# A change to a kernel

A Trainium2 kernel in raw Bass for eight cores. Each change is traced through the code before it is run; then its result is given, and at the end why.

## The inputs

From the reference program:

~~~python
D_MODEL = 1024
BATCH = 4
SEQ = 8192
DEPTH = 4
CHUNK = 64
EXPAND = 2
D_MIX = EXPAND * D_MODEL
D_A = D_MIX // 2
D_B = D_MIX - D_A
D_C = D_MIX // 2
D_D = D_MIX - D_C
POOL_WINDOWS = (2, 4, 8, 16)
N_POOL_GROUPS = len(POOL_WINDOWS)
POOL_GROUP = D_A // N_POOL_GROUPS
SHORT_CONV = 3
SGU_BLOCK = 128
SGU_HEADS = 4
SGU_HEAD_DIM = D_C // SGU_HEADS
CONF_CONV = 31
IN_EVEN = 2 * D_A + 4 * D_B
IN_ODD = 3 * D_C + 3 * D_D
N_EVEN = (DEPTH + 1) // 2
N_ODD = DEPTH // 2
DEEPNORM_ALPHA = (2 * DEPTH) ** 0.25
DEEPNORM_BETA = (8 * DEPTH) ** -0.25
LN_EPS = 1e-5
kernel_name = "hybrid_pool_conv_sgu_conformer_deepnorm"
def setup_inputs(seed: int = 0) -> dict:
    key = jax.random.key(seed)
    ks = jax.random.split(key, 20)
    f32 = jnp.float32
    nrm = lambda k, shp, sc: (jax.random.normal(k, shp, f32) * sc).astype(f32)
    return {
        "x": nrm(ks[0], (BATCH, SEQ, D_MODEL), 1.0),
        "ln_g": 1.0 + nrm(ks[1], (DEPTH, D_MODEL), 0.02),
        "ln_b": nrm(ks[2], (DEPTH, D_MODEL), 0.02),
        "w_in_even": nrm(ks[3], (N_EVEN, D_MODEL, IN_EVEN), D_MODEL ** -0.5),
        "w_out_even": nrm(ks[4], (N_EVEN, D_MIX, D_MODEL), DEEPNORM_BETA * D_MIX ** -0.5),
        "pool_w": nrm(ks[5], (N_EVEN, N_POOL_GROUPS, POOL_GROUP, POOL_GROUP), POOL_GROUP ** -0.5),
        "pool_scale": 1.0 + nrm(ks[6], (N_EVEN, D_A), 0.1),
        "sconv_w": nrm(ks[7], (N_EVEN, SHORT_CONV, D_B), SHORT_CONV ** -0.5),
        "sconv_b": nrm(ks[8], (N_EVEN, D_B), 0.02),
        "w_in_odd": nrm(ks[9], (N_ODD, D_MODEL, IN_ODD), D_MODEL ** -0.5),
        "w_out_odd": nrm(ks[10], (N_ODD, D_MIX, D_MODEL), DEEPNORM_BETA * D_MIX ** -0.5),
        "sgu_ln_g": 1.0 + nrm(ks[11], (N_ODD, D_C), 0.02),
        "sgu_ln_b": nrm(ks[12], (N_ODD, D_C), 0.02),
        "sgu_w": nrm(ks[13], (N_ODD, SGU_HEADS, SGU_BLOCK, SGU_BLOCK), SGU_BLOCK ** -0.5),
        "sgu_b": 1.0 + nrm(ks[14], (N_ODD, SGU_HEADS, SGU_BLOCK), 0.01),
        "dconv_w": nrm(ks[15], (N_ODD, CONF_CONV, D_D), CONF_CONV ** -0.5),
        "dconv_b": nrm(ks[16], (N_ODD, D_D), 0.02),
        "dnorm_g": 1.0 + nrm(ks[17], (N_ODD, D_D), 0.02),
        "dnorm_b": nrm(ks[18], (N_ODD, D_D), 0.02),
    }
~~~

## The kernel

This version passes the check below. Parts that the changes do not touch are left out, as marked.

~~~python
import numpy as np
from contextlib import ExitStack
import concourse.bass as bass
import concourse.mybir as mybir
from concourse.bass_utils import run_bass_kernel_spmd
F32 = mybir.dt.float32
BF16 = mybir.dt.bfloat16
AF = mybir.ActivationFunctionType
ALU = mybir.AluOpType
D = 1024
NT = 4096
HIN = 144
ALPHA = float((2 * 4) ** 0.25)
EPS = 1e-5
POOL_W = (2, 4, 8, 16)
STS = [(0, 768), (768, 1664), (1664, 2560), (2560, 3328), (3328, 4096)]
HX = (144, 128, 64, 32)
HO = (128, 128, 32, 0)
HZ = (0, 128, 0, 32)
ZH = 128
NB = (NT + ZH) // 16
WX = 912
WO = 896
FG = (3, 2, 1, 0)
SEQ = [(l, s) for l in range(4) for s in range(len(STS))]
NK = len(SEQ)
# ... lines 27 to 29 left out
    def add(name, n):
        nonlocal pos
        lay[name] = pos
        pos += n
# ... lines 34 to 44 left out
COL, NCOL = col_layout()
def halves(lo, hi):
    m = (lo + hi) // 2
    return [(lo, m), (m, hi)]
def subtiles(s, e, halo):
    out = [(-halo, halo)] if (s == 0 and halo) else []
    return out + [(t, 128) for t in range(s, e, 128)]
def in_subs(l, s):
    a, b = STS[s]
    if l == 0 and s == 0:
        return [(-144, 32), (-128, 128)] + subtiles(a, b, 0)
    return subtiles(a, b, HX[l])
def hc(l, s):
    return HX[l] if s == 0 else 0
def out_subs(l, s):
    a, b = STS[s]
    if l % 2 == 0:
        return [(n, [(0, n, t, 1)]) for (t, n) in subtiles(a, b, HO[l])]
    ho = HO[l] if s == 0 else 0
    W4 = (b - a + ho) // 4
    lst = []
    for c in range(0, 4 * W4, 128):
        segs = []
        p = c
        while p < c + 128:
            f, B = p // W4, p % W4
            m = min(W4 - B, c + 128 - p)
            segs.append((p - c, m, a - ho + 4 * B + f, 4))
            p += m
        lst.append((128, segs))
    return lst
def even_dims(l, s):
    a, e = STS[s]
    n0 = e - a
    hx, ho = (HX[l], HO[l]) if s == 0 else (0, 0)
    return hx + n0, ho + n0, hx - ho, hx
def odd_dims(l, s):
    a, e = STS[s]
    n0 = e - a
    if s == 0:
        return n0 + HZ[l], n0 + HO[l], HZ[l], HO[l]
    return n0, n0, 0, 0
class Sig:
    def __init__(self, name, table, step=1):
        self.name = name
        self.step = step
        self.n = 0
        self.sem = None
        self.values = table.setdefault(name, {})
    def up(self, *key):
        self.n += self.step
        if key:
            self.values[key] = self.n
        return self.step
    def mark(self, *key):
        self.values[key] = self.n
    def at(self, *key):
        return self.values.get(key, 0)
class Eng:
    def __init__(self, e):
        self.e = e
        self.seen = {}
    def wait_ge(self, sig, value):
        if value > self.seen.get(sig.name, 0):
            self.seen[sig.name] = value
            self.e.wait_ge(sig.sem, value)
class Dry:
    def __getattr__(self, name):
        return lambda *a, **k: self
UNITS = [(k, u) for k, (l, s) in enumerate(SEQ) for u in (list(range(8)) + [11, 10, 9, 8] if l % 2 == 0 else list(range(12)))]
class Plan:
    def __init__(self):
        self.ev = []
# ... lines 118 to 123 left out
        self.pace = 1
        self.unit = 0
        self.rb = 0
        self.rslot = {}
# ... lines 128 to 130 left out
    def add(self, *e):
        self.ev.append(e)
    def tload(self, k, idx):
        self.tile_no[k, idx] = len(self.tile_no)
        self.add("Tload", k, idx)
    def give(self, item):
        if item[0] == "cast":
            n = self.ncast
            self.ncast += 1
            self.cast_no[item[1]] = n
            self.add("cast", n, item[1])
            self.made.add(item[1])
        else:
            self.add(*item)
            self.made.add(item)
    def ticks(self, lst, n):
        if lst and n:
            self.add("mark", self.ntick)
            self.ntick += 1
        for _ in range(n):
            if lst:
                self.give(lst.pop(0))
    def tick(self):
        self.ticks(self.urgent, 2)
        n = min(self.pace, self.quota)
        self.quota -= n
        self.ticks(self.bg, n)
    def need(self, names):
        while any(x not in self.made for x in names):
            self.give(self.urgent.pop(0) if self.urgent else self.bg.pop(0))
    def unit_pieces(self, l, u):
        if l % 2 == 0 and u >= 8:
            return [("wsc", l, u, 0), ("wsc", l, u, 1), ("fs", l // 2, u - 8)]
        if l == 0:
            return [("w0", u)]
        return [("wsc", l, u, pc) for pc in range(4)]
    def load_unit(self, j):
        if j >= len(UNITS):
            return
        k, u = UNITS[j]
        l, s = SEQ[k]
        if l == 0 and s == 0 and u < 8:
            self.add("Wcp", j)
            if u + 2 < 8:
# ... lines 175 to 177 left out
        else:
            self.need(self.unit_pieces(l, u))
            self.add("W", j)
    def next_unit(self):
        self.unit += 1
        return self.unit - 1
    def rload(self, k, idx):
        self.rslot[k, idx] = self.rb
        self.rb += 1
        self.add("Rload", k, idx)
    def preload(self, k):
        if k + 1 < NK:
            l, s = SEQ[k + 1]
            for idx in range(min(4, len(in_subs(l, s)))):
                self.tload(k + 1, idx)
    def fuse(self, i, g):
        self.need([("fl", i, 8), ("fl", i, 2 * g), ("fl", i, 2 * g + 1)])
        self.add("fuse", i, g)
        self.made.add(("fs", i, g))
    def lcast(self, l):
        return [("cast", ("wsc", l, u, pc)) for u in range(8 if l % 2 == 0 else 12) for pc in range(4)]
    def ga(self, l):
        return [("cast", ("wsc", l, 8 + j, hf)) for j in FG for hf in range(2)]
    def taps(self, i):
        return [("cast", ("wsc", "taps", i, q)) for q in range(8)]
    def fuse_loads(self, i):
        return [("cast", ("fl", i, 8))] + [("cast", ("fl", i, 2 * g + m2)) for g in FG for m2 in range(2)]
    def even(self, k):
        l, s = SEQ[k]
        for q in range(8):
            if k == 0 and q >= 4:
                self.fuse(0, FG[q - 4])
            if l == 0 and s == 2 and q % 2 == 1:
                self.fuse(1, FG[q // 2])
            if s == 3 and q == 1:
                self.add("oload", l // 2)
            if s == 3 and q == 4:
                self.add("oset", l // 2)
            j = self.next_unit()
# ... lines 217 to 237 left out
    def tap(self, k, q):
        self.need([("wsc", "taps", SEQ[k][0] // 2, q)])
        self.add("tap", k, q)
    def c(self, k, u, qq, j):
        self.add("c", k, u, qq, j)
        if qq == 1:
            self.load_unit(j + 3)
    def odd(self, k):
# ... lines 246 to 290 left out
        for u in range(2):
            j = self.next_unit()
            for c in range(4):
                self.add("g", k, u, c, j)
                if u == 0 and c % 2 == 1:
                    q = 6 + c // 2
                    self.add("czR", k, q - 2)
# ... lines 298 to 300 left out
                    self.add("czW", k, q)
                if u == 1 and c % 2 == 1:
                    self.add("czR", k, 6 + c // 2)
                if u == 1 and c >= 2:
                    self.add("sqr", k, c + 2)
            self.load_unit(j + 3)
            self.ticks(self.urgent, 4)
        self.preload(k)
        for u in range(4):
            j = self.next_unit()
            for qq in range(2):
# ... lines 312 to 321 left out
                else:
                    self.add("step", k, 2 * n - 4)
                    if n < 7:
                        self.add("step", k, 2 * n - 3)
        if k + 1 < NK and SEQ[k + 1][0] % 2 == 1:
            self.tap(k + 1, 0)
            self.tap(k + 1, 1)
    def t_one(self, k, idx):
        self.add("T", k, idx)
        if idx + 4 < len(in_subs(*SEQ[k])):
            self.tload(k, idx + 4)
    def out_one(self, kp, idx):
        subs = out_subs(*SEQ[kp])
        if idx + 2 < len(subs):
            self.rload(kp, idx + 2)
        self.add("o", kp, idx)
        if SEQ[kp][0] % 2 == 1:
            self.ticks(self.bg, 2)
    def build(self):
# ... lines 341 to 345 left out
        for k in range(NK + 1):
# ... lines 347 to 389 left out
            else:
                self.odd(k)
        assert not self.bg and not self.urgent
        return self
def build_program():
    plan = Plan().build()
    table = {}
    emit(Dry(), plan, table, True)
    nc = bass.Bass("TRN2", target_bir_lowering=False, dynamic_dma_scratch_size=8192)
    emit(nc, plan, table, False)
    return nc
class Region:
    def __init__(self, area, off, shape, dt):
        n = 1
        for v in shape:
            n *= v
        size = n * (2 if dt is BF16 else 4)
        self.end = off + -(-size // 256) * 256
        a = area[:, off // 2:(off + size) // 2]
        if dt is F32:
            a = a.bitcast(F32)
        if len(shape) == 2:
            a = a.rearrange("p (a b) -> p a b", a=shape[0])
        self.ap = a
def emit(nc, plan, table, dry):
    real = bass.Bass("TRN2", target_bir_lowering=False, dynamic_dma_scratch_size=8192) if dry else nc
    with ExitStack() as st:
        emit_in(real, plan, table, dry, st)
def emit_in(nc, plan, table, dry, st):
    def dram(name, shape, dt, kind):
        return nc.dram_tensor(name, list(shape), dt, kind=kind).ap()
# ... lines 421 to 439 left out
    xs_b = dram("xs_b", [128 + NT, D], F32, "Internal")
    wu_s = dram("wu_s", [4, 12, 128, 4096], BF16, "Internal")
    wt_s = dram("wt_s", [2, 8, 128, 768], BF16, "Internal")
    zd = dram("zd", [8, 128, 16, NB], BF16, "Internal")
    czd = dram("czd", [8, 128 * WO], BF16, "Internal")
    def sb(name, shape, dt):
        return st.enter_context(nc.sbuf_tensor(name, list(shape), dt))
# ... lines 447 to 460 left out
    Bias = sb("Bias", [128, 8, 128], F32)
    wbuf = sb("wbuf", [128, 3, 8, 512], BF16)
    xb16 = sb("xb16", [128, 4, D], BF16)
    xT = sb("xT", [128, 8, WX], BF16)
# ... lines 465 to 472 left out
    def reg(shape, dt, at=None):
        nonlocal pos
        r = Region(area, pos if at is None else at, shape, dt)
        if at is None:
            pos = r.end
        return r.ap
# ... lines 479 to 482 left out
    dd = [reg([WO], F32, mark + i * 3584) for i in range(3)]
    s1 = [reg([WO], BF16, mark + 10752 + i * 1792) for i in range(2)]
    zp = [reg([16, WO // 16 + 2], BF16) for _ in range(2)]
    cz = [reg([16, WO // 16], BF16) for _ in range(2)]
    th = [reg([512], BF16) for _ in range(2)]
    sgc = [reg([512], BF16) for _ in range(2)]
    t1 = reg([WO], F32)
    t2 = th
    at_sum = pos
    ssum = reg([WO], F32)
    ssq = reg([WO], F32)
    reg([WO], BF16)
    sqb = [reg([WO], BF16, at_sum + i * 1792) for i in range(5)] + [reg([WO], BF16, mark + 14336 + i * 1792) for i in range(3)]
    pos = 0
    fz = reg([8, 1024], BF16)
    fpw = reg([8, 256], BF16)
    fst = reg([8, 256], BF16)
    ez = [reg([2 + WX], BF16) for _ in range(2)]
    hsb = [reg([456], BF16) for _ in range(2)]
    sgb = [reg([456], BF16) for _ in range(2)]
    gm = [reg([WO], BF16) for _ in range(2)]
    X = [reg([16 + WX], F32) for _ in range(2)]
    SA = [reg([16 + WX], F32) for _ in range(2)]
    SB = reg([16 + WX], F32)
    acc = [reg([WO], F32) for _ in range(2)]
    sga = [reg([WO], BF16) for _ in range(2)]
    wsf = reg([512], F32, 0)
    bsg = reg([1024], F32, 2048)
    sgr = reg([512], F32, 6144)
    maskT = reg([128], F32, 8192)
    ps = st.enter_context(nc.psum_tensor("ps", [128, 8 * 512], F32))
    def bank(b):
        return ps[:, b * 512:(b + 1) * 512]
    def col(name, idx=0):
        c = COL[name] + idx
        return colp[:, c:c + 1]
    every = []
    def sig(name, step=1):
        s = Sig(name, table, step)
        if not dry:
            s.sem = st.enter_context(nc.semaphore(name))
        every.append(s)
        return s
    mm = sig("mm_done")
    ac = sig("act_done")
    dv = sig("dve_done")
    po = sig("pool_done")
    c_rep, c_colp, c_corr = (sig(n, 16) for n in ("rep_in", "colp_in", "corr_in"))
    x_in = [sig("x_in%d" % i, 16) for i in range(4)]
    r_in = [sig("r_in%d" % i, 16) for i in range(3)]
    y_out = [sig("y_out%d" % i, 16) for i in range(3)]
    w_in = [sig("w_in%d" % i, 16) for i in range(3)]
    w_f32 = [[sig("w_f32_%d%d" % (i, pc), 16) for pc in range(4)] for i in range(2)]
    w_back = [sig("w_back%d" % i, 16) for i in range(3)]
    cast = [sig("cast%d" % i, 16) for i in range(8)]
    fused = sig("fused_out", 16)
    taps_in = [sig("taps_in%d" % i, 16) for i in range(2)]
    z_out = [sig("z_out%d" % i, 16) for i in range(2)]
    z_in = [sig("z_in%d" % i, 16) for i in range(2)]
    cz_out = [sig("cz_out%d" % i, 16) for i in range(2)]
    cz_in = [sig("cz_in%d" % i, 16) for i in range(2)]
    set_in = [sig("set_in%d" % i, 16) for i in range(4)]
    lng_in, lnb_in = sig("lng_in", 16), sig("lnb_in", 16)
    x_of = [(xin, HIN), (xs_a, 128), (xs_b, 128), (xs_a, 128)]
    y_of = [(xs_a, 128), (xs_b, 128), (xs_a, 128), (out, 0)]
    tile_of = {n: key for key, n in plan.tile_no.items()}
    rows_of = {n: key for key, n in plan.rslot.items()}
    banks = table.setdefault("banks", {})
    def casted(name):
        n = plan.cast_no[name]
        return cast[n % 8], cast[n % 8].at(n)
    def stores_of(k):
        n = len(out_subs(*SEQ[k]))
        return [(y_out[plan.rslot[k, idx] % 3], ("y", k, idx)) for idx in range(n - 3, n)]
    def tile_rows(k, idx):
        l, s = SEQ[k]
        t0, n = in_subs(l, s)[idx]
        t, off = x_of[l]
        a = t[t0 + off:t0 + off + n, :]
        return a.rearrange("(i t) d -> i t d", i=32) if l % 2 else a.rearrange("(t i) d -> i t d", i=32)
    def phase_rows(k, idx, f):
        l, s = SEQ[k]
        t0, n = in_subs(l, s)[idx]
        t, off = x_of[l]
        return t[t0 + off:t0 + off + n, :].rearrange("(b f) d -> f b d", f=4)[f, :, :]
    def seg_rows(t, off, seg):
        _, m, t0, step = seg
        r = t0 + off
        if step == 1:
            return t[r:r + m, :]
        f = r % 4
        return t[r - f:r - f + 4 * m, :].rearrange("(b f) d -> f b d", f=4)[f, :, :]
    def kq_order(l):
        if l % 2 == 0:
            return list(range(8, 16)) + [6, 7, 4, 5, 2, 3, 0, 1]
        return list(range(6)) + list(range(8, 14)) + [6, 7, 14, 15]
    def tensor(e):
        pe = Eng(e)
        ring = 0
        held = set()
        owner = [None] * 8
        early = {}
        tiles = {}
        def take(by, *key):
            nonlocal ring
            while ring % 8 in held:
                ring += 1
            b = ring % 8
            ring += 1
            if owner[b]:
                pe.wait_ge(owner[b][0], owner[b][0].at(*owner[b][1]))
            owner[b] = (by, key)
            banks[key] = b
            return b
        def proj(key, by, slot, c0, cols):
            b = take(by, *key)
            for kc in range(8):
                a = cols(kc)
                n = a.free_size() if len(a.shape) == 2 else a.shape[1] * a.shape[2] * a.shape[3]
                i = e.matmul(bank(b)[:, 0:n], lhsT=wbuf[:, slot, kc, c0:c0 + 128], rhs=a, start=kc == 0, stop=kc == 7)
            i.then_inc(mm.sem, mm.up(*key))
        def flat(lo, hi):
            return lambda kc: xT[:, kc, lo:hi]
        def phased(k, fh):
            Wz, Wo, _, _ = odd_dims(*SEQ[k])
            h = Wz - Wo
            return lambda kc: xT[:, kc, h:h + Wo].rearrange("p (c f b) -> p f c b", f=4, b=32)[:, 2 * fh:2 * fh + 2, :, :]
        def unit_ready(k, j):
            l, _ = SEQ[k]
            if j < 8:
                pe.wait_ge(po, po.at("wcp", j, 3))
            else:
                pe.wait_ge(w_in[j % 3], w_in[j % 3].at("w", j))
            pe.wait_ge(dv, dv.at("T", k, len(in_subs(*SEQ[k])) - 1))
        def out_products(kp, idx, ks, first, last):
            l, _ = SEQ[kp]
            subs = out_subs(*SEQ[kp])
            n = subs[idx][0]
            c0 = sum(m[0] for m in subs[:idx])
            for h in range(2):
                b = early[kp, idx][h]
                for kq in ks:
                    if l == 0:
                        by = po if kq % 2 == 0 else ac
                        pe.wait_ge(by, by.at("wo0", kq))
                    else:
                        pe.wait_ge(*casted(("wout", l, kq)))
                    pe.wait_ge(dv, dv.at("cc", kp, kq))
                    i = e.matmul(bank(b)[0:n, 0:512], lhsT=concat[:, kq, c0:c0 + n], rhs=wout[:, kq, h * 512:(h + 1) * 512], start=kq == first, stop=kq == last)
                if ks[-1] == last:
                    i.then_inc(mm.sem, mm.up("o", kp, idx, h))
        for ev in plan.ev:
            what = ev[0]
            if what == "v":
                _, k, idx, j0, j1 = ev
                l, s = SEQ[k]
                c0 = in_subs(l, s)[idx][0] - STS[s][0] + hc(l, s)
                bs = [take(ac, "v", k, idx, gg) for gg in range(2)]
                for gg, j in enumerate((j0, j1)):
                    pe.wait_ge(w_in[j % 3], w_in[j % 3].at("w", j))
                    pe.wait_ge(dv, dv.at("T", k, idx))
                    for kc in range(8):
                        i = e.matmul(bank(bs[gg])[:, 0:512], lhsT=xT[:, kc, c0:c0 + 128], rhs=wbuf[:, j % 3, kc, :], start=kc == 0, stop=kc == 7)
                    i.then_inc(mm.sem, mm.up("v", k, idx, gg))
            elif what == "vend":
                _, k, j0, j1 = ev
                mm.mark("unit", j0)
                mm.mark("unit", j1)
            elif what == "oe":
                _, kp, idx = ev
                early[kp, idx] = [take(dv, "o", kp, idx, h) for h in range(2)]
                held.update(early[kp, idx])
                out_products(kp, idx, list(range(8)), 0, 15)
            elif what == "o":
                _, kp, idx = ev
                order = kq_order(SEQ[kp][0])
                ks = order
                if (kp, idx) in early:
                    ks = order[8:]
                else:
                    early[kp, idx] = [take(dv, "o", kp, idx, h) for h in range(2)]
                out_products(kp, idx, ks, order[0], order[15])
                held.difference_update(early[kp, idx])
            elif what == "b1":
                _, k, q, j = ev
                Wx, _, _, _ = even_dims(*SEQ[k])
                unit_ready(k, j)
                for hi_, (lo, hi) in enumerate(halves(0, Wx)):
                    proj(("h", k, q, hi_), ac, j % 3, 0, flat(lo, hi))
                    proj(("C", k, q, hi_), dv, j % 3, 128, flat(lo, hi))
            elif what == "b2":
                _, k, q, j = ev
                _, Wo, ox, _ = even_dims(*SEQ[k])
                for hi_, (lo, hi) in enumerate(halves(0, Wo)):
                    proj(("gb", k, q, hi_), ac, j % 3, 256, flat(ox + lo, ox + hi))
                    proj(("B", k, q, hi_), dv, j % 3, 384, flat(ox + lo, ox + hi))
                mm.mark("unit", j)
            elif what == "a":
                _, k, g, j = ev
                Wx, Wo, ox, _ = even_dims(*SEQ[k])
                unit_ready(k, j)
                for qq in range(2):
                    for hi_, (lo, hi) in enumerate(halves(0, Wx)):
                        proj(("xa", k, g, qq, hi_), ac, j % 3, qq * 128, flat(lo, hi))
                for qq in range(2):
                    for hi_, (lo, hi) in enumerate(halves(0, Wo)):
                        proj(("ga", k, g, qq, hi_), ac, j % 3, 256 + qq * 128, flat(ox + lo, ox + hi))
                mm.mark("unit", j)
            elif what == "fuse":
                _, i_, g = ev
                pe.wait_ge(*casted(("fl", i_, 8)))
                for k2 in range(2):
                    pe.wait_ge(*casted(("fl", i_, 2 * g + k2)))
                for kc in range(8):
                    b = take(dv if kc % 2 else ac, "fuse", i_, g, kc)
# ... lines 698 to 700 left out
            elif what == "oset":
                _, i_ = ev
                pe.wait_ge(dv, dv.at("mask", i_))
                pe.wait_ge(po, po.at("ones"))
                for n in (1, 2):
                    pe.wait_ge(set_in[n], set_in[n].at("set", i_))
                for q in range(8):
                    hd = q // 2
# ... lines 709 to 711 left out
                    i.then_inc(mm.sem, mm.up("bias", i_, q))
                pe.wait_ge(c_colp, c_colp.at("colp"))
                b = take(dv, "dbm", i_)
                for q in range(8):
                    i = e.matmul(bank(b)[:, 0:1], lhsT=onesF[:], rhs=col("db%d" % i_, q), start=q == 0, stop=q == 7)
                i.then_inc(mm.sem, mm.up("dbm", i_))
            elif what == "d":
# ... lines 719 to 725 left out
                for fh in range(2):
                    proj(("th", k, q, fh), ac, j % 3, qq * 256, phased(k, fh))
                    proj(("z", k, q, fh), dv, j % 3, qq * 256 + 128, phased(k, fh))
                mm.mark("unit", j)
            elif what == "g":
                _, k, u, c, j = ev
                unit_ready(k, j)
                for fh in range(2):
                    proj(("gd", k, u * 4 + c, fh), ac, j % 3, c * 128, phased(k, fh))
                mm.mark("unit", j)
            elif what == "c":
                _, k, u, qq, j = ev
# ... lines 738 to 747 left out
                n0 = len(in_subs(*SEQ[k])) - nch
                pe.wait_ge(ac, ac.at("v", k, n0 + nch - 1, 1))
                pe.wait_ge(dv, dv.at("mask", SEQ[k][0] // 2))
                for c in range(nch):
                    i = e.matmul(bank(bs[c // 4])[:, (c % 4) * 128:(c % 4) * 128 + 128], lhsT=vn[:, c, q * 128:(q + 1) * 128], rhs=wsT[:, u, :], start=True, stop=True)
                i.then_inc(mm.sem, mm.up("sgu", k, q))
                for fh in range(2):
                    proj(("u", k, q, fh), dv, j % 3, qq * 256 + 128, phased(k, fh))
                mm.mark("unit", j)
            elif what == "cv":
                _, k, q = ev
                _, Wo, _, _ = odd_dims(*SEQ[k])
                Bc = Wo // 16
                pe.wait_ge(z_in[q % 2], z_in[q % 2].at("z", k, q))
                if k == SEQ.index((1, 0)):
                    pe.wait_ge(po, po.at("zpad", k, q % 2))
                pe.wait_ge(dv, dv.at("exp", k, q))
                for gp in range(2):
                    b = take(ac, "cz", k, q, gp)
                    for g8 in range(8):
                        g = gp * 8 + g8
                        for d in range(3):
                            i = e.matmul(bank(b)[:, g8 * Bc:(g8 + 1) * Bc], lhsT=wc[q % 2][:, g * 3 + d, :], rhs=zp[q % 2][:, g, 2 - d:2 - d + Bc], start=d == 0, stop=d == 2)
                    i.then_inc(mm.sem, mm.up("cz", k, q, gp))
                mm.mark("cv", k, q)
            elif what == "stat":
                _, k = ev
                _, Wo, _, _ = odd_dims(*SEQ[k])
                H = Wo // 2
                for h in range(2):
                    b1 = take(ac, "mean", k, h)
                    b2 = take(dv, "var", k, h)
                    for q in range(8):
                        pe.wait_ge(cz_in[q % 2], cz_in[q % 2].at("cz", k, q))
                        i = e.matmul(bank(b1)[:, 0:H], lhsT=onesB, rhs=concat[:, 8 + q, h * H:(h + 1) * H], start=q == 0, stop=q == 7)
                    i.then_inc(mm.sem, mm.up("mean", k, h))
                    pe.wait_ge(ac, ac.at("sq", k, 7))
                    for q in range(8):
                        i = e.matmul(bank(b2)[:, 0:H], lhsT=onesB, rhs=sqb[q][:, h * H:(h + 1) * H], start=q == 0, stop=q == 7)
                    i.then_inc(mm.sem, mm.up("var", k, h))
    def scalar(e):
        act = Eng(e)
        nth = 0
        th_free = [None, None]
        act.wait_ge(c_colp, c_colp.at("colp"))
        for ev in plan.ev:
            what = ev[0]
            if what == "v":
                _, k, idx, _, _ = ev
                l, s = SEQ[k]
                vi = (in_subs(l, s)[idx][0] - STS[s][0]) // 128 + (1 if s == 0 and HX[l] == 128 else 0)
                slot = stat_slot("v", k, idx)
                act.wait_ge(po, po.at("vnm", k, idx))
                for gg in range(2):
                    act.wait_ge(mm, mm.at("v", k, idx, gg))
                    e.activation(out=vn[:, vi, gg * 512:(gg + 1) * 512], in_=bank(banks["v", k, idx, gg]), func=AF.Identity,
                                 scale=mvt[:, slot, 2:3], bias=mvt[:, slot, 3:4]).then_inc(ac.sem, ac.up("v", k, idx, gg))
            elif what == "o":
                _, kp, idx = ev
                n = out_subs(*SEQ[kp])[idx][0]
                slot = stat_slot("o", kp, idx)
                a = rbuf[0:n, plan.rslot[kp, idx] % 3, :]
                act.wait_ge(dv, dv.at("on", kp, idx))
                act.wait_ge(po, po.at("ors", kp, idx))
                e.activation(out=a, in_=a, func=AF.Copy, scale=mvt[0:n, slot, 2:3]).then_inc(ac.sem, ac.up("oa", kp, idx))
            elif what == "wo0" and ev[1] % 2:
                kq = ev[1]
                act.wait_ge(r_in[kq % 3], r_in[kq % 3].at("wo0", kq))
                act.wait_ge(po, po.at("wcp", 7, 3))
                e.activation(out=wout[:, kq, :], in_=rbuf[:, kq % 3, :], func=AF.Copy).then_inc(ac.sem, ac.up("wo0", kq))
            elif what == "b1":
                _, k, q, _ = ev
                l, s = SEQ[k]
                Wx, _, _, hx = even_dims(l, s)
                z = ez[q % 2]
                if s > 0:
                    act.wait_ge(dv, dv.at("cc", k, 8 + q - 2) if q >= 2 else dv.at("cc", k - 1, 8 + q + 6))
                    act.wait_ge(ac, ac.at("zh", k - 1, q))
                    e.activation(out=z[:, 0:2], in_=zh[:, q, :], func=AF.Copy).then_inc(ac.sem, ac.up("z0", k, q))
                for hi_, (lo, hi) in enumerate(halves(0, Wx)):
                    act.wait_ge(mm, mm.at("h", k, q, hi_))
                    if q > 0:
                        act.wait_ge(dv, dv.at("C", k, q - 1, hi_))
                    elif k > 0:
                        act.wait_ge(dv, dv.at("blockend", k - 1))
                    e.activation(out=hsb[hi_][:, 0:hi - lo], in_=bank(banks["h", k, q, hi_])[:, 0:hi - lo], func=AF.Copy).then_inc(ac.sem, ac.up("h", k, q, hi_))
                act.wait_ge(dv, dv.at("z", k, q))
                e.activation(out=zh[:, q, :], in_=z[:, Wx:Wx + 2], func=AF.Copy).then_inc(ac.sem, ac.up("zh", k, q))
            elif what == "conv3":
                _, k, q = ev
                l, s = SEQ[k]
                i_ = l // 2
                _, Wo, ox, _ = even_dims(l, s)
                act.wait_ge(dv, dv.at("z", k, q))
                if s > 0:
                    act.wait_ge(ac, ac.at("z0", k, q))
                if q >= 2:
                    act.wait_ge(dv, dv.at("cc", k, 8 + q - 2))
                e.activation(out=acc[q % 2][:, 0:Wo], in_=ez[q % 2][:, 2 + ox:2 + ox + Wo], func=AF.Identity,
                             scale=col("cw%d" % i_, 16 + q), bias=col("cb%d" % i_, q)).then_inc(ac.sem, ac.up("acc", k, q))
            elif what == "b2":
                _, k, q, _ = ev
                _, Wo, _, _ = even_dims(*SEQ[k])
                for hi_, (lo, hi) in enumerate(halves(0, Wo)):
                    act.wait_ge(mm, mm.at("gb", k, q, hi_))
                    if q > 0:
                        act.wait_ge(dv, dv.at("B", k, q - 1, hi_))
                    e.activation(out=sgb[hi_][:, 0:hi - lo], in_=bank(banks["gb", k, q, hi_])[:, 0:hi - lo], func=AF.Silu).then_inc(ac.sem, ac.up("gb", k, q, hi_))
            elif what == "a":
                _, k, g, _ = ev
                l, s = SEQ[k]
                Wx, Wo, _, hx = even_dims(l, s)
                for qq in range(2):
                    q = 2 * g + qq
                    if g < 3:
                        act.wait_ge(dv, dv.at("pl", k, 2 * (g + 1) + qq))
                    if s > 0:
                        act.wait_ge(ac, ac.at("hist", k - 1, q))
                        e.activation(out=X[qq][:, 0:16], in_=hist[:, q, :], func=AF.Copy).then_inc(ac.sem, ac.up("x0", k, q))
                    for hi_, (lo, hi) in enumerate(halves(0, Wx)):
                        act.wait_ge(mm, mm.at("xa", k, g, qq, hi_))
                        e.activation(out=X[qq][:, 16 + lo:16 + hi], in_=bank(banks["xa", k, g, qq, hi_])[:, 0:hi - lo], func=AF.Copy).then_inc(ac.sem, ac.up("xa", k, g, qq, hi_))
# ... lines 870 to 877 left out
            elif what == "fuse":
                _, i_, g = ev
                if (i_, g) != (0, 3):
                    act.wait_ge(fused, fused.at(i_, g + 1) if g < 3 else fused.at(0, 0))
                for kc in range(0, 8, 2):
                    act.wait_ge(mm, mm.at("fuse", i_, g, kc))
# ... lines 884 to 937 left out
            elif what == "fin1":
                k = ev[1]
                _, Wo, _, _ = odd_dims(*SEQ[k])
                H = Wo // 2
# ... lines 942 to 964 left out
    nstat = {}
    for ev in plan.ev:
        if ev[0] in ("v", "o"):
            nstat[ev[0:3]] = len(nstat)
    stat_at = {n: key for key, n in nstat.items()}
    def stat_slot(*key):
        return nstat[key] % 4
    def vector(e):
# ... lines 973 to 988 left out
        for ev in plan.ev:
# ... lines 990 to 992 left out
            elif what == "T":
# ... lines 994 to 996 left out
                c0 = t0 - STS[s][0] + hc(l, s)
                sl = plan.tile_no[k, idx] % 4
                dve.wait_ge(x_in[sl], x_in[sl].at("x", k, idx))
                if idx == 0 and k > 0:
                    dve.wait_ge(mm, mm.at("unit", unit_end[k - 1]))
                if k == 0 and idx == 1:
                    dve.wait_ge(dv, dv.n)
                e.transpose(out=xT[:, :, c0:c0 + n].rearrange("p k (t i) -> p t k i", i=32),
# ... lines 1005 to 1008 left out
            elif what == "o":
# ... lines 1010 to 1012 left out
                slot = stat_slot("o", kp, idx)
                rb = plan.rslot[kp, idx] % 3
                dve.wait_ge(r_in[rb], r_in[rb].at("r", kp, idx))
                for h in range(2):
# ... lines 1017 to 1024 left out
            elif what == "b1":
# ... lines 1026 to 1037 left out
                for hi_, (lo, hi) in enumerate(halves(0, Wx)):
                    dve.wait_ge(mm, mm.at("C", k, q, hi_))
                    dve.wait_ge(ac, ac.at("h", k, q, hi_))
                    e.tensor_tensor(out=z[:, 2 + lo:2 + hi], in0=bank(banks["C", k, q, hi_])[:, 0:hi - lo], in1=hsb[hi_][:, 0:hi - lo], op=ALU.mult).then_inc(dv.sem, dv.up("C", k, q, hi_))
                if s == 0 and l == 2:
                    dve.wait_ge(dv, dv.n)
                    e.tensor_scalar(out=z[:, 2:2 + hx], in0=z[:, 2:2 + hx], scalar1=col("flag"), scalar2=None, op0=ALU.mult).then_inc(dv.sem, dv.up())
# ... lines 1045 to 1063 left out
            elif what == "a":
# ... lines 1065 to 1071 left out
                for qq in range(2):
# ... lines 1073 to 1075 left out
                    if g < 3:
                        dve.wait_ge(dv, dv.at("cc", k, 2 * (g + 1) + qq))
                    if s == 0 and l == 2:
                        dve.wait_ge(ac, ac.at("hist", k, q))
                        e.tensor_scalar(out=x[:, 16:16 + hx], in0=x[:, 16:16 + hx], scalar1=col("flag"), scalar2=None, op0=ALU.mult).then_inc(dv.sem, dv.up())
# ... lines 1081 to 1104 left out
            elif what == "fuse":
                _, i_, g = ev
                if (i_, g) != (0, 3):
                    dve.wait_ge(fused, fused.at(i_, g + 1) if g < 3 else fused.at(0, 0))
                for kc in range(1, 8, 2):
                    dve.wait_ge(mm, mm.at("fuse", i_, g, kc))
# ... lines 1111 to 1177 left out
            elif what == "fin1":
                k = ev[1]
                _, Wo, _, _ = odd_dims(*SEQ[k])
                H = Wo // 2
# ... lines 1182 to 1191 left out
            elif what == "step":
# ... lines 1193 to 1205 left out
                if c == 10:
                    dv.mark("blockend", k)
    unit_end = {UNITS[j][0]: j for j in range(len(UNITS))}
    th_slot = {}
    for ev in plan.ev:
        if ev[0] == "d":
            Wz, Wo, _, _ = odd_dims(*SEQ[ev[1]])
            for part in ([2] if Wz > Wo else []) + [0, 1]:
                th_slot["z", ev[1], ev[2], part] = len(th_slot) % 2
    def gpsimd(e):
# ... lines 1216 to 1218 left out
        e.memset(smalls[:, 1:2], EPS).then_inc(po.sem, po.up("ones"))
        for ev in plan.ev:
            what = ev[0]
            if what == "Tload":
                _, k, idx = ev
                l, s = SEQ[k]
                _, n = in_subs(l, s)[idx]
                g = plan.tile_no[k, idx]
                if g >= 4:
                    pool.wait_ge(dv, dv.at("T", *tile_of[g - 4]))
# ... lines 1229 to 1231 left out
                for q in range(4):
                    if l % 2 and n == 32:
                        for f in range(4):
                            e.dma_start(out=xb16[q * 32 + f * 8:q * 32 + f * 8 + 8, g % 4, 0:256],
# ... lines 1236 to 1241 left out
            elif what == "cast":
                _, n, name = ev
                c = cast[n % 8]
                if name[1] == "taps":
                    o = wt_s[name[2], name[3]]
                    i = taps_d[name[2], name[3]]
                elif name[0] == "wsc":
                    _, l, u, pc = name
                    if l % 2 == 0 and u >= 8:
                        o = wu_s[l, u].rearrange("p (k n) -> p k n", k=8)[:, pc * 4:(pc + 1) * 4, 256:512]
                        i = wGA_d[l // 2, u - 8].rearrange("p (k n) -> p k n", k=8)[:, pc * 4:(pc + 1) * 4, :]
                    else:
                        o = wu_s[l, u][:, pc * 1024:(pc + 1) * 1024]
                        i = (wO_d if l % 2 else wB_d)[l // 2, u][:, pc * 1024:(pc + 1) * 1024]
                elif name[0] == "wout":
# ... lines 1257 to 1270 left out
            elif what == "Wcp":
                j = ev[1]
                if j >= 3:
                    pool.wait_ge(mm, mm.at("unit", j - 3))
                    pool.wait_ge(w_back[j % 3], w_back[j % 3].at(j - 3))
                f = wout[:, (j % 2) * 8:(j % 2) * 8 + 8, :].bitcast(F32).rearrange("p a b -> p (a b)")
                o = wbuf[:, j % 3, :, :].rearrange("p k n -> p (k n)")
                for pc in range(4):
                    sl = slice(pc * 1024, (pc + 1) * 1024)
                    pool.wait_ge(w_f32[j % 2][pc], w_f32[j % 2][pc].at(j))
                    e.tensor_copy(out=o[:, sl], in_=f[:, sl]).then_inc(po.sem, po.up("wcp", j, pc))
            elif what == "wo0" and ev[1] % 2 == 0:
                kq = ev[1]
                pool.wait_ge(r_in[kq % 3], r_in[kq % 3].at("wo0", kq))
# ... lines 1285 to 1294 left out
            elif what == "o":
# ... lines 1296 to 1298 left out
                slot = stat_slot("o", kp, idx)
                rb = plan.rslot[kp, idx] % 3
                pool.wait_ge(dv, dv.at("stats", "o", kp, idx))
                e.tensor_tensor(out=mvt[0:n, slot, 2:3], in0=mvt[0:n, slot, 1:2], in1=smalls[0:n, 0:1], op=ALU.pow).then_inc(po.sem, po.up("ors", kp, idx))
# ... lines 1303 to 1320 left out
                    pool.wait_ge(dv, dv.at("dc", k, c))
                    e.tensor_tensor(out=a, in0=a, in1=ssq[:, 0:Wo], op=ALU.mult).then_inc(po.sem, po.up("dd", k, c))
    def sync(e):
        sp = Eng(e)
        e.dma_start(out=rep8[:], in_=rep_d).then_inc(c_rep.sem, c_rep.up("rep"))
        e.dma_start(out=colp[:], in_=colpack_d).then_inc(c_colp.sem, c_colp.up("colp"))
        e.dma_start(out=corr[:].rearrange("p g t -> p (g t)"), in_=corr_d).then_inc(c_corr.sem, c_corr.up("corr"))
        for ev in plan.ev:
            what = ev[0]
            if what == "Rload":
                _, kp, idx = ev
                l = SEQ[kp][0]
                n, segs = out_subs(*SEQ[kp])[idx]
                g = plan.rslot[kp, idx]
                if g >= 3:
                    y = y_out[g % 3]
                    sp.wait_ge(y, y.at("y", *rows_of[g - 3]))
                else:
                    for kq in (13, 14, 15):
                        by = po if kq % 2 == 0 else ac
                        sp.wait_ge(by, by.at("wo0", kq))
                if l > 0:
                    for y, key in stores_of(kp - 5):
                        sp.wait_ge(y, y.at(*key))
                src, off = x_of[l]
                r = r_in[g % 3]
                for sg in segs:
                    e.dma_start(out=rbuf[sg[0]:sg[0] + sg[1], g % 3, :], in_=seg_rows(src, off, sg)).then_inc(r.sem, r.up("r", kp, idx))
            elif what == "wo0":
                kq = ev[1]
                if kq >= 3:
                    by = po if (kq - 3) % 2 == 0 else ac
                    sp.wait_ge(by, by.at("wo0", kq - 3))
                r = r_in[kq % 3]
                e.dma_start(out=rbuf[:, kq % 3, :], in_=wout_d[0][:, kq * 1024:(kq + 1) * 1024]).then_inc(r.sem, r.up("wo0", kq))
            elif what == "Wstage":
                u = ev[1]
                f = wout[:, (u % 2) * 8:(u % 2) * 8 + 8, :].bitcast(F32).rearrange("p a b -> p (a b)")
                for pc in range(4):
                    sl = slice(pc * 1024, (pc + 1) * 1024)
                    if u >= 2:
                        sp.wait_ge(po, po.at("wcp", u - 2, pc))
                    if u == 1:
                        sp.wait_ge(x_in[2], x_in[2].at("x", 0, 2))
                    c = w_f32[u % 2][pc]
                    e.dma_start(out=f[:, sl], in_=wB_d[0, u][:, sl]).then_inc(c.sem, c.up(u))
            elif what == "Wback":
                j = ev[1]
                sp.wait_ge(po, po.at("wcp", j, 3))
                c = w_back[j % 3]
                e.dma_start(out=wu_s[0, j], in_=wbuf[:, j % 3, :, :].rearrange("p k n -> p (k n)")).then_inc(c.sem, c.up(j))
            elif what == "W":
                j = ev[1]
                k, u = UNITS[j]
                l, _ = SEQ[k]
                for name in plan.unit_pieces(l, u):
                    if name[0] == "wsc":
                        sp.wait_ge(*casted(name))
                    elif name[0] == "fs":
                        sp.wait_ge(fused, fused.at(*name[1:]))
                    else:
                        sp.wait_ge(w_back[u % 3], w_back[u % 3].at(u))
                sp.wait_ge(mm, mm.at("unit", j - 3))
                if j - 3 < 8:
                    sp.wait_ge(w_back[j % 3], w_back[j % 3].at(j - 3))
                if j >= 11:
                    sp.wait_ge(w_in[j % 3], w_in[j % 3].at("w", j - 3))
                c = w_in[j % 3]
                e.dma_start(out=wbuf[:, j % 3, :, :].rearrange("p k n -> p (k n)"), in_=wu_s[l, u]).then_inc(c.sem, c.up("w", j))
            elif what == "fuse":
                _, i_, g = ev
                sp.wait_ge(ac, ac.at("fuse", i_, g, 6))
                sp.wait_ge(dv, dv.at("fuse", i_, g, 7))
                e.dma_start(out=wu_s[2 * i_, 8 + g].rearrange("p (k n) -> p k n", k=8)[:, :, 0:256], in_=fst).then_inc(fused.sem, fused.up(i_, g))
            elif what == "oload":
                i_ = ev[1]
                sp.wait_ge(dv, dv.at("blockend", SEQ.index((2 * i_, 3)) - 1))
                sp.wait_ge(mm, mm.at("fuse", 1, 0, 7))
                o = (wsf, bsg, sgr[0:1, :], maskT)
                i = (wsT_d[i_], sgb_d[i_:i_ + 1, :].partition_broadcast(128), sgub_d[i_:i_ + 1, :], maskT_d)
                for n in range(4):
                    e.dma_start(out=o[n], in_=i[n]).then_inc(set_in[n].sem, set_in[n].up("set", i_))
            elif what == "lnload":
                l = ev[1]
                if l > 0:
                    kp = SEQ.index((l, 0)) - 1
                    last = len(out_subs(*SEQ[kp])) - 1
                    sp.wait_ge(dv, dv.at("on", kp, last))
                    sp.wait_ge(po, po.at("ob", kp, last))
                e.dma_start(out=lng[:], in_=lng_d[l:l + 1, :].partition_broadcast(128)).then_inc(lng_in.sem, lng_in.up(l))
                e.dma_start(out=lnb[:], in_=lnb_d[l:l + 1, :].partition_broadcast(128)).then_inc(lnb_in.sem, lnb_in.up(l))
            elif what == "tap":
                _, k, q = ev
                i_ = SEQ[k][0] // 2
                sp.wait_ge(*casted(("wsc", "taps", i_, q)))
                if q >= 2:
                    sp.wait_ge(dv, dv.at("exp", k, q - 2))
                elif SEQ[k][1] > 0:
                    sp.wait_ge(dv, dv.at("exp", k - 1, q + 6))
                c = taps_in[q % 2]
                sp.wait_ge(c, c.n)
                e.dma_start(out=wtap[:, q % 2, :], in_=wt_s[i_, q]).then_inc(c.sem, c.up("tap", k, q))
            elif what == "d":
                _, k, q, _ = ev
                l, s = SEQ[k]
                Wz, _, hz, _ = odd_dims(l, s)
                b0 = (STS[s][0] - hz + ZH) // 16
                sp.wait_ge(dv, dv.at("zq", k, q))
                c = z_out[q % 2]
                sp.wait_ge(c, c.n)
                e.dma_start(out=zd[q, :, :, b0:b0 + Wz // 16], in_=concat[:, 8 + q, 0:Wz].rearrange("p (f b) -> p f b", f=16)).then_inc(c.sem, c.up("z", k, q))
            elif what == "zR":
                _, k, q = ev
                l, s = SEQ[k]
                _, Wo, _, ho = odd_dims(l, s)
                Bc = Wo // 16
                b0 = (STS[s][0] - ho + ZH) // 16
                p0 = 2 if b0 < 2 else 0
                sp.wait_ge(z_out[q % 2], z_out[q % 2].at("z", k, q))
# ... lines 1440 to 1478 left out
_CACHE = {}
def _get_program():
    if "nc" not in _CACHE:
        _CACHE["nc"] = build_program()
    return _CACHE["nc"]
def _unit(w, cols):
    sub = w[:, cols]
    n = sub.shape[1]
    return np.ascontiguousarray(sub.reshape(4, 8, 32, n).transpose(0, 2, 1, 3)).reshape(128, 8 * n)
# ... lines 1488 to 1492 left out
    def blk(base, q):
        return base + q * 128 + np.arange(128)
# ... lines 1495 to 1526 left out
    def cols8(v):
        return np.asarray(v, f).reshape(8, 128).T
# ... lines 1529 to 1560 left out
def kernel(**inputs):
    nc = _get_program()
    maps = prepare_inputs(**inputs)
    res = run_bass_kernel_spmd(nc, maps, core_ids=list(range(8)))
    outp = np.empty((4, 8192, D), np.float32)
    for c in range(8):
        b, hf = c // 2, c % 2
        outp[b, hf * NT:(hf + 1) * NT] = res.results[c]["out"]
    return outp
~~~

## The check

Each version is built for the chip and then run in the instruction-level simulator with its race detector on. The run must end, and the outputs must be finite and agree with the reference within bounds. A version can fail by a data race, a semaphore race, a deadlock, NaN or inf, wrong values, a read of memory that it has not written, or a refusal by the build. The simulator fills memory that was never written with NaN and refuses most reads of bytes that still belong to an earlier tile.

## Change 1, to the kernel above

~~~diff
--- before.py
+++ after.py
@@ -531,7 +531,8 @@
     x_in = [sig("x_in%d" % i, 16) for i in range(4)]
     r_in = [sig("r_in%d" % i, 16) for i in range(3)]
     y_out = [sig("y_out%d" % i, 16) for i in range(3)]
-    w_in = [sig("w_in%d" % i, 16) for i in range(3)]
+    w_in_sp = [sig("w_in_sp%d" % i, 16) for i in range(3)]
+    w_in_act = [sig("w_in_act%d" % i, 16) for i in range(3)]
     w_f32 = [[sig("w_f32_%d%d" % (i, pc), 16) for pc in range(4)] for i in range(2)]
     w_back = [sig("w_back%d" % i, 16) for i in range(3)]
     cast = [sig("cast%d" % i, 16) for i in range(8)]
@@ -551,6 +552,8 @@
     def casted(name):
         n = plan.cast_no[name]
         return cast[n % 8], cast[n % 8].at(n)
+    def w_in(j):
+        return (w_in_act if UNITS[j][0] > 0 else w_in_sp)[j % 3]
     def stores_of(k):
         n = len(out_subs(*SEQ[k]))
         return [(y_out[plan.rslot[k, idx] % 3], ("y", k, idx)) for idx in range(n - 3, n)]
@@ -612,7 +615,7 @@
             if j < 8:
                 pe.wait_ge(po, po.at("wcp", j, 3))
             else:
-                pe.wait_ge(w_in[j % 3], w_in[j % 3].at("w", j))
+                pe.wait_ge(w_in(j), w_in(j).at("w", j))
             pe.wait_ge(dv, dv.at("T", k, len(in_subs(*SEQ[k])) - 1))
         def out_products(kp, idx, ks, first, last):
             l, _ = SEQ[kp]
@@ -639,7 +642,7 @@
                 c0 = in_subs(l, s)[idx][0] - STS[s][0] + hc(l, s)
                 bs = [take(ac, "v", k, idx, gg) for gg in range(2)]
                 for gg, j in enumerate((j0, j1)):
-                    pe.wait_ge(w_in[j % 3], w_in[j % 3].at("w", j))
+                    pe.wait_ge(w_in(j), w_in(j).at("w", j))
                     pe.wait_ge(dv, dv.at("T", k, idx))
                     for kc in range(8):
                         i = e.matmul(bank(bs[gg])[:, 0:512], lhsT=xT[:, kc, c0:c0 + 128], rhs=wbuf[:, j % 3, kc, :], start=kc == 0, stop=kc == 7)
@@ -815,6 +818,24 @@
                 act.wait_ge(r_in[kq % 3], r_in[kq % 3].at("wo0", kq))
                 act.wait_ge(po, po.at("wcp", 7, 3))
                 e.activation(out=wout[:, kq, :], in_=rbuf[:, kq % 3, :], func=AF.Copy).then_inc(ac.sem, ac.up("wo0", kq))
+            elif what == "W" and UNITS[ev[1]][0] > 0:
+                j = ev[1]
+                k, u = UNITS[j]
+                l, _ = SEQ[k]
+                for name in plan.unit_pieces(l, u):
+                    if name[0] == "wsc":
+                        act.wait_ge(*casted(name))
+                    elif name[0] == "fs":
+                        act.wait_ge(fused, fused.at(*name[1:]))
+                    else:
+                        act.wait_ge(w_back[u % 3], w_back[u % 3].at(u))
+                act.wait_ge(mm, mm.at("unit", j - 3))
+                if j - 3 < 8:
+                    act.wait_ge(w_back[j % 3], w_back[j % 3].at(j - 3))
+                if j >= 11:
+                    act.wait_ge(w_in(j - 3), w_in(j - 3).at("w", j - 3))
+                c = w_in(j)
+                e.dma_start(out=wbuf[:, j % 3, :, :].rearrange("p k n -> p (k n)"), in_=wu_s[l, u]).then_inc(c.sem, c.up("w", j))
             elif what == "b1":
                 _, k, q, _ = ev
                 l, s = SEQ[k]
@@ -1369,7 +1390,7 @@
                 sp.wait_ge(po, po.at("wcp", j, 3))
                 c = w_back[j % 3]
                 e.dma_start(out=wu_s[0, j], in_=wbuf[:, j % 3, :, :].rearrange("p k n -> p (k n)")).then_inc(c.sem, c.up(j))
-            elif what == "W":
+            elif what == "W" and UNITS[ev[1]][0] == 0:
                 j = ev[1]
                 k, u = UNITS[j]
                 l, _ = SEQ[k]
@@ -1384,8 +1405,8 @@
                 if j - 3 < 8:
                     sp.wait_ge(w_back[j % 3], w_back[j % 3].at(j - 3))
                 if j >= 11:
-                    sp.wait_ge(w_in[j % 3], w_in[j % 3].at("w", j - 3))
-                c = w_in[j % 3]
+                    sp.wait_ge(w_in(j - 3), w_in(j - 3).at("w", j - 3))
+                c = w_in(j)
                 e.dma_start(out=wbuf[:, j % 3, :, :].rearrange("p k n -> p (k n)"), in_=wu_s[l, u]).then_inc(c.sem, c.up("w", j))
             elif what == "fuse":
                 _, i_, g = ev
~~~

### Trace

1. The diff, hunk by hunk.
- `w_in` (three sigs) becomes `w_in_sp` and `w_in_act`, three each, step 16.
- `def w_in(j)` picks the list by `UNITS[j][0] > 0`, then `j % 3`.
- `unit_ready` and the PE `"v"` branch wait on `w_in(j)`.
- `scalar` gains a `"W"` branch for k > 0: waits on casts, `fused`, `w_back`, `mm` and `w_in(j - 3)`, then a DMA of `wu_s[l, u]` into `wbuf` slot `j % 3`.
- `sync` keeps `"W"` for k == 0, with the new names.

2. Which j goes where? `UNITS` gives each k twelve units, so j = 0..11 belong to k = 0. Of these, u < 8 at l = 0, s = 0 take `Wcp`, and j = 8..11 (u = 11, 10, 9, 8) take `"W"` on SP. From j = 12 to j = 239 every load goes to ACT. The conditions `> 0` and `== 0` are complementary, so each W event is issued once. In the `scalar` chain the branch sits among tests on other event names, and no printed earlier branch takes `"W"`.

3. Counter bookkeeping. `w_in_sp0..2` get `up` only in `sync`, `w_in_act0..2` only in `scalar`. Slots: j = 8 → sp2 at 16, 9 → sp0 at 16, 10 → sp1 at 16, 11 → sp2 at 32. On ACT, 12 → act0 at 16, 13 → act1 at 16, 15 → act0 at 32. A middle trip, j = 120: slot 0, the 37th load (12, 15, …, 120), value 592. Last, j = 239: slot 2, loads 14 to 239, 76 of them, value 1216. Would a single shared Sig have gone wrong? Its n would be advanced by two functions in separate passes, out of step with run order; the split names avoid this. The dry pass fills `table`, so PE finds values from both lists. The semaphore count rises by three to about sixty, against the 256 on the core, of which some are reserved.

4. Can a wait be met by a different increment? The skill's DMA page warns that two DMAs in flight on one semaphore can fill each other's count. DMA j + 3 on act(j % 3) is issued only after `act.wait_ge(mm, mm.at("unit", j))` and `act.wait_ge(w_in(j), ...)` in its own terms, so load j is complete and PE has already passed its wait for it. One DMA is in flight per semaphore.

5. The handover from SP to ACT. j = 12 writes slot 0, last written by j = 9 on SP and read by PE in unit 9. The new branch waits on `mm.at("unit", 9)` and, since 12 >= 11, on `w_in(9)`, which is `w_in_sp[0]` at 16. Both the read and the old write are ordered. Likewise 13 waits on sp1 at 16 and 14 on sp2 at 32. `j - 3 < 8` never holds on ACT (9 is the least), and the older `Wback` read of the slot was already awaited by SP for j = 8, 9, 10 before overwriting. The handover is sound.

6. The DRAM source. `wu_s[0, 0..7]` is written by `Wback`; for j = 12, u = 0, ACT waits `w_back[0].at(0)` = 16. Could u = 3's increments fill that? `Wcp` for 3 waits `w_back[0].at(0)` before filling the buffer, and `Wback` 3 waits `wcp` 3, so the first increment is complete. For later layers the pieces are casts: ACT waits `casted(name)` itself, and for fused units `fused.at(l // 2, u - 8)`. `fused` stores are serialised by the evacuators' waits before `fst` is rewritten. `seen` belongs to each `Eng`, so ACT issues its own waits and inherits nothing from SP. The cast reuse guard is partly in left-out lines; its issue is untouched by the diff.

7. Does ACT block on something that needs later ACT work? At W(j) it waits for `mm` at unit j - 3. In the printed order, `self.add("g", ...)` four times precedes `self.load_unit(j + 3)`; `c` loads only after qq == 1. So the matmuls of unit j - 3 stand before W in the plan. Those matmuls wait in `take` for banks given out eight takes before, whose ACT evacuations belong to events at or before the same point: `"g"`, `"b1"`, `"b2"`, `"a"` evacuate at the same event. ACT processes that event before W.
Example: j = 12 follows unit 9 (u = 10, g = 2). PE's `"a"` takes eight banks for xa and ga, ACT's `"a"` copies the xa banks, then the ga lines are left out; W comes after. No cycle among the printed lines. For `"v"`, `vend` sets the mark to the last `v` matmul; the position of its load is in left-out lines of `odd`.

8. The other waits of W from ACT. `need` puts the cast events before `self.add("W", j)`, so Pool reaches them from earlier plan positions. `fuse` is also earlier, and SP's store for it waits on `ac.at("fuse", i_, g, 6)`, already emitted by ACT's own branch. `w_back` needs only SP and Pool work of k = 0. No dependency points to an ACT event after W.

9. What did SP lose? Formerly later SP events stood behind `mm.at("unit", j - 3)`. Do any lean on it?
- `Rload` waits on `y_out` of g - 3, and on `stores_of(kp - 5)`.
- `oload` waits on `blockend` and `mm.at("fuse", 1, 0, 7)`.
- `lnload` waits on `on` and `ob`.
- `d` waits on `zq` and its own `z_out`.
- `fuse` waits on `ac` and `dv`.

10. One gap deserves care: `tap` for l = 3, s = 0, q = 0 and 1 has no `exp` wait, since `SEQ[k][1]` is 0. The old readers are `exp` of (1, 4), q = 6 and 7. Is SP still ordered after them? PE's `cv` waits `dv.at("exp", k, q)`; the output products of (1, 4) follow from those results through `cc`; its rows are stored on `y_out`; and the layer 2 `Rload`s on SP wait on those `y_out` values, g - 3 earlier. They precede the layer 3 taps in the plan. The same chain orders layer 3's `zd` writes after layer 1's `zR` reads, since `cv` waits `z_in`. So this order survives without W.

11. `zR` and later sync lines (1440 to 1478) are partly left out; whether a wait there leaned on W cannot be told. `seen` does the right thing for explicit waits: a wait that W's larger `mm` value used to suppress is now emitted.

12. Legality. ACT may issue a plain copy by hardware descriptor generation, per the skill's DMA page. Shapes match: 128 rows of 4096 bf16, one 8 KiB run per partition, the same dtype on both sides. No new memory. The ACT queue issues asynchronously, and readers wait on the full completion count, not on queue order.

13. Weighing. The riskiest new access is the first ACT write into `wbuf` slot 0 at j = 12, closed by `act.wait_ge(mm, mm.at("unit", j - 3))` with `act.wait_ge(w_in(j - 3), ...)`. A blocked ACT queue is the next risk, closed by the plan order of step 7. No fault was found; what remains is an unseen use of the old list or an unseen order on SP. The forecast is that the version passes, perhaps at a different speed.

Verdict before the run: it passes the check (chance of passing: 86 in 100).

### Result

The version passed the check. It also gave the right result on a Trainium2 chip.

## Why change 1 passed

A near version deadlocked:

~~~text
DeadlockException: Deadlock detected!
simulate(): machine quiescent with 5 timeline(s) still parked — deadlock:
  Core 0: ACT waits for PE, PE waits for ACT.
  Core 0: ACT is stuck at I-27337 (EventSemaphore, just before kernel.py:887): mm_done (Sem100) is 96 and must be >= 97. PE I-737 (Matmult, kernel.py:602) would add 1, but comes 9 instructions after I-728, where PE is stuck; 2433 more instructions would add to it.
  Core 0: PE is stuck at I-728 (EventSemaphore, just before kernel.py:602): w_in2 (Sem119) is 16 and must be >= 1232. ACT I-27449 (DMACopy, kernel.py:835) would add 16, but comes 112 instructions after I-27337, where ACT is stuck; 76 more instructions would add to it.
[cut]
~~~

From that version to this one:

~~~diff
--- before.py
+++ after.py
@@ -532,5 +532,6 @@
     r_in = [sig("r_in%d" % i, 16) for i in range(3)]
     y_out = [sig("y_out%d" % i, 16) for i in range(3)]
-    w_in = [sig("w_in%d" % i, 16) for i in range(3)]
+    w_in_sp = [sig("w_in_sp%d" % i, 16) for i in range(3)]
+    w_in_act = [sig("w_in_act%d" % i, 16) for i in range(3)]
     w_f32 = [[sig("w_f32_%d%d" % (i, pc), 16) for pc in range(4)] for i in range(2)]
     w_back = [sig("w_back%d" % i, 16) for i in range(3)]
@@ -552,4 +553,6 @@
         n = plan.cast_no[name]
         return cast[n % 8], cast[n % 8].at(n)
+    def w_in(j):
+        return (w_in_act if UNITS[j][0] > 0 else w_in_sp)[j % 3]
     def stores_of(k):
         n = len(out_subs(*SEQ[k]))
@@ -613,5 +616,5 @@
                 pe.wait_ge(po, po.at("wcp", j, 3))
             else:
-                pe.wait_ge(w_in[j % 3], w_in[j % 3].at("w", j))
+                pe.wait_ge(w_in(j), w_in(j).at("w", j))
             pe.wait_ge(dv, dv.at("T", k, len(in_subs(*SEQ[k])) - 1))
         def out_products(kp, idx, ks, first, last):
@@ -640,5 +643,5 @@
                 bs = [take(ac, "v", k, idx, gg) for gg in range(2)]
                 for gg, j in enumerate((j0, j1)):
-                    pe.wait_ge(w_in[j % 3], w_in[j % 3].at("w", j))
+                    pe.wait_ge(w_in(j), w_in(j).at("w", j))
                     pe.wait_ge(dv, dv.at("T", k, idx))
                     for kc in range(8):
@@ -831,6 +834,6 @@
                     act.wait_ge(w_back[j % 3], w_back[j % 3].at(j - 3))
                 if j >= 11:
-                    act.wait_ge(w_in[j % 3], w_in[j % 3].at("w", j - 3))
-                c = w_in[j % 3]
+                    act.wait_ge(w_in(j - 3), w_in(j - 3).at("w", j - 3))
+                c = w_in(j)
                 e.dma_start(out=wbuf[:, j % 3, :, :].rearrange("p k n -> p (k n)"), in_=wu_s[l, u]).then_inc(c.sem, c.up("w", j))
             elif what == "b1":
@@ -1403,6 +1406,6 @@
                     sp.wait_ge(w_back[j % 3], w_back[j % 3].at(j - 3))
                 if j >= 11:
-                    sp.wait_ge(w_in[j % 3], w_in[j % 3].at("w", j - 3))
-                c = w_in[j % 3]
+                    sp.wait_ge(w_in(j - 3), w_in(j - 3).at("w", j - 3))
+                c = w_in(j)
                 e.dma_start(out=wbuf[:, j % 3, :, :].rearrange("p k n -> p (k n)"), in_=wu_s[l, u]).then_inc(c.sem, c.up("w", j))
             elif what == "fuse":
~~~

The easiest place to break is the counting of the weight-load semaphores. `Sig.up` records a running total when a function body is walked, but `scalar` and `sync` are walked separately, so one Sig shared by both does not follow run order. The split fixes this: `w_in_sp` is raised only in `sync`, `w_in_act` only in `scalar`, and `return (w_in_act if UNITS[j][0] > 0 else w_in_sp)[j % 3]` makes every waiter use the issuer's list.

The near version kept one `w_in`. Slot 2 has 76 ACT loads, j = 14 to 239, worth 1216. PE wanted `w_in2` at 1232, which is 1216 + 16: the value given to SP's first slot-2 load, j = 8, if `scalar` was counted first. The message shows 16: that load had landed, since ACT had reached none of its own and SP's next one, j = 11, waits for unit 8. `mm_done` stood at 96, which fits units 0 to 7 (8 each) plus four fuses of 8 (their increments are partly left out). So PE was stuck at unit 8, and ACT waited for count 97 before reaching the loads that would raise `w_in2`.

With the split, j = 8 is `w_in_sp[2]` at 16. The handover is closed by `act.wait_ge(w_in(j - 3), ...)` and the wait on `mm.at("unit", j - 3)`. The rule comes from the code; the message confirms it.

The trace in hindsight. Step 3 decided it: a shared Sig's n would be "out of step with run order", which is the near version's fault; its values 592 and 1216 recount correctly. Step 5 closed the handover.

Two steps are false in detail. Step 7, "banks given out eight takes before": PE's `"c"` branch, in left-out lines, passes over a bank when `ring % 8 == 7`, so it can be seven. Step 8, "`w_back` needs only SP and Pool work": for j >= 3 `Wcp` also waits on `mm.at("unit", j - 3)`, so PE and its evacuators count too. Neither changes the outcome.

Step 7's position of W after unit 9, and step 11, rested on left-out lines; the pass settles both for the simulator, and the chip gave the right result.

To carry over. When DMA loads on one semaphore are divided between two issuing queues whose code is walked separately, check that each recorded wait value matches the order in which the increments happen at run time, and that each waiter names the issuer's semaphore.
